# A change to a kernel

A Trainium2 kernel in Tile for eight cores. Each change is traced through the code before it is run; then its result is given, and at the end why.

## The inputs

From the reference program:

~~~python
D_MODEL = 1024
BATCH = 1
SEQ = 1024
DEPTH = 1
N_MEM = 256
DN_HEADS = 4
DN_HEAD_DIM = 128
DN_CONV = 4
DN_CHUNK = 64
SA_HEADS = 4
SA_HEAD_DIM = 64
SA_KV_RANK = 128
IDX_HEADS = 8
IDX_DIM = 64
IDX_TOPK_MAX = 256
QBLOCK = 128
MEM_HEADS = 4
MEM_HEAD_DIM = 64
DN_WIDTH = DN_HEADS * DN_HEAD_DIM
SA_WIDTH = SA_HEADS * SA_HEAD_DIM
MEM_WIDTH = MEM_HEADS * MEM_HEAD_DIM
MIX_WIDTH = DN_WIDTH + SA_WIDTH + MEM_WIDTH
IN_SPLITS = (
    DN_WIDTH, DN_WIDTH, DN_WIDTH, DN_WIDTH, DN_HEADS, DN_HEADS,
    SA_WIDTH, SA_KV_RANK, SA_WIDTH, IDX_HEADS * IDX_DIM, IDX_DIM, IDX_HEADS,
    MEM_WIDTH, MEM_WIDTH,
)
IN_WIDTH = sum(IN_SPLITS)
DEEPNORM_ALPHA = (2.0 * DEPTH) ** 0.25
DEEPNORM_BETA = (8.0 * DEPTH) ** -0.25
LN_EPS = 1e-5
RMS_EPS = 1e-6
kernel_name = 'hybrid_deltanet_dsa_memory_deepnorm'
_drawn_inputs = setup_float32
def setup_float32(seed: int = 0) -> dict:
    key = jax.random.key(0)
    ks = jax.random.split(key, 14)
    nrm = jax.random.normal
    x = nrm(ks[0], (BATCH, SEQ, D_MODEL), jnp.float32)
    mem = nrm(ks[1], (BATCH, N_MEM, D_MODEL), jnp.float32)
    w_in = nrm(ks[2], (DEPTH, D_MODEL, IN_WIDTH), jnp.float32) * D_MODEL ** -0.5
    v0 = 2 * DN_WIDTH
    w_in = w_in.at[:, :, v0:v0 + DN_WIDTH].multiply(DEEPNORM_BETA)
    conv_w = nrm(ks[3], (DEPTH, DN_CONV, 3 * DN_WIDTH), jnp.float32) * DN_CONV ** -0.5
    dn_a_log = jnp.log(jax.random.uniform(ks[4], (DEPTH, DN_HEADS), jnp.float32, 1.0, 16.0))
    dt = jnp.exp(jax.random.uniform(ks[5], (DEPTH, DN_HEADS), jnp.float32,
                                    float(np.log(1e-3)), float(np.log(1e-1))))
    dn_dt_bias = dt + jnp.log(-jnp.expm1(-dt))
    dn_norm_w = 1.0 + 0.02 * nrm(ks[6], (DEPTH, DN_HEAD_DIM), jnp.float32)
    kv_norm_w = 1.0 + 0.02 * nrm(ks[7], (DEPTH, SA_KV_RANK), jnp.float32)
    w_uk = nrm(ks[8], (DEPTH, SA_HEADS, SA_KV_RANK, SA_HEAD_DIM), jnp.float32) * SA_KV_RANK ** -0.5
    w_uv = nrm(ks[9], (DEPTH, SA_HEADS, SA_KV_RANK, SA_HEAD_DIM), jnp.float32) * (SA_KV_RANK ** -0.5 * DEEPNORM_BETA)
    w_mem_kv = nrm(ks[10], (DEPTH, D_MODEL, 2 * MEM_WIDTH), jnp.float32) * D_MODEL ** -0.5
    w_mem_kv = w_mem_kv.at[:, :, MEM_WIDTH:].multiply(DEEPNORM_BETA)
    w_out = nrm(ks[11], (DEPTH, MIX_WIDTH, D_MODEL), jnp.float32) * (MIX_WIDTH ** -0.5 * DEEPNORM_BETA)
    ln_g = 1.0 + 0.02 * nrm(ks[12], (DEPTH, D_MODEL), jnp.float32)
    ln_b = 0.02 * nrm(ks[13], (DEPTH, D_MODEL), jnp.float32)
    return {'x': x, 'mem': mem, 'w_in': w_in, 'conv_w': conv_w, 'dn_a_log': dn_a_log,
            'dn_dt_bias': dn_dt_bias, 'dn_norm_w': dn_norm_w, 'kv_norm_w': kv_norm_w,
            'w_uk': w_uk, 'w_uv': w_uv, 'w_mem_kv': w_mem_kv, 'w_out': w_out,
            'ln_g': ln_g, 'ln_b': ln_b}
def setup_float32(seed=0):
    import zlib
    import numpy as np
    out = dict(_drawn_inputs(seed))
    spreads = {}
    factors = {'mem': 6.608,
     'dn_a_log': 2.915,
     'dn_norm_w': 59.472,
     'kv_norm_w': 26.665,
     'w_uk': 2.796,
     'w_mem_kv': 5.886,
     'ln_g': 8.359,
     'ln_b': 7.939}
    for name, (base, spread) in spreads.items():
        noise = np.random.default_rng([zlib.crc32(name.encode()), seed]).standard_normal(out[name].shape)
        drawn = base * np.exp(spread * noise) if base else spread * noise
        out[name] = __import__('jax').numpy.asarray(drawn.astype(out[name].dtype))
    for name, factor in factors.items():
        out[name] = (out[name] * factor).astype(out[name].dtype)
    return out
def setup_inputs():
    return {k: jnp.asarray(v).astype(jnp.bfloat16) for k, v in setup_float32(0).items()}
~~~

## The kernel

This version passes the check below. Parts that the changes do not touch are left out, as marked.

~~~python
import math
import ml_dtypes
import numpy as np
import concourse.bass as bass
from concourse import mybir
from concourse.libnrt import PhysicalAddress, get_dma_mask_from_physical, logical_to_physical_core_id
F32 = mybir.dt.float32
BF = mybir.dt.bfloat16
FP16 = mybir.dt.float16
A = mybir.AluOpType
AF = mybir.ActivationFunctionType
AX = mybir.AxisListType
GROUPS = [list(range(8))]
ALPHA = 2.0 ** 0.25
NIT = 11
BIS_MID = 3.0
SHIFT = 2.0 ** -10
COARSE = range(1, 9)
def input_shard_spec():
    return {}
def _consts():
    i = np.arange(128)
# ... lines 23 to 30 left out
    cb = np.concatenate([ident, ones] + masks, 1).astype(ml_dtypes.bfloat16)
    maskT = np.where(i[None, :] >= i[:, None], 0.0, -1e30).astype(np.float32)
    cols = np.zeros((128, 16), np.float32)
    cols[:, 0] = 4e-6
# ... lines 35 to 40 left out
    cols[:, 5] = BIS_MID - SHIFT
    cols[:, 8:16] = np.arange(1, 9)[None]
    cf = np.concatenate([maskT, (i[None, :] >= i[:, None]).astype(np.float32), cols], 1).astype(np.float32)
    key = np.arange(1024)
    r, rem = key // 128, key % 128
# ... lines 46 to 49 left out
    k2[1, 0:1024] = kpos % 8
    k2[:, 1024:] = np.repeat(slopes, 128)[None]
    cm = np.zeros((8, 128, 1024), np.float32)
    for p in range(8):
        q = np.arange(128)
        t = (q // 64) * 512 + p * 64 + q % 64
        cm[p] = np.where(kpos[None, :] > t[:, None], -1e4, BIS_MID)
    pc = np.zeros((8, 128, 4), np.float32)
    for p in range(8):
# ... lines 59 to 61 left out
def kernel(tc, ins, outs):
    nc = tc.nc
    V, S, G, T = nc.vector, nc.scalar, nc.gpsimd, nc.tensor
# ... lines 65 to 76 left out
    def mm(tile, out_ap, lhsT, rhs, start=True, stop=True):
        ins_ = T.matmul(out_ap, lhsT=lhsT, rhs=rhs, start=start, stop=stop)
        _chain(tile, ins_)
        return ins_
    def tr(tile, out_ap, in_ap, ident):
        ins_ = T.transpose(out_ap, in_ap, ident)
        _chain(tile, ins_)
        return ins_
    NOSYNC = mybir.DependencyInfo(mybir.DependencyClass.NoSync, mybir.DependencyReason.DATA)
    SYNC = mybir.DependencyInfo(mybir.DependencyClass.Sync, mybir.DependencyReason.DATA)
    def after(a, b, kind=NOSYNC):
        tc.add_manual_dep(a.ins, b.ins.name, kind, reason="order")
    phase = {"pre": None, "members": []}
    def new_phase(name):
        pre = S.preload_act_table_set(name)
        for m in phase["members"]:
            after(pre, m)
        phase["pre"], phase["members"] = pre, []
    def act(out_ap, in_ap, func, **kw):
        ins_ = S.activation(out_ap, in_ap, func, **kw)
        if func in (AF.Ln, AF.Tanh):
            after(ins_, phase["pre"])
            phase["members"].append(ins_)
        return ins_
    def _chain(tile, ins_):
        prev = last.get(id(tile))
        if prev is not None:
            tc.add_manual_dep(
                ins_.ins, prev[1].ins.name,
                mybir.DependencyInfo(mybir.DependencyClass.NoSync, mybir.DependencyReason.DATA),
                reason="order in bank",
            )
        last[id(tile)] = (tile, ins_)
    with tc.sbuf_pool(name="sb", bufs=1) as sb, tc.psum_pool(name="pp", bufs=1) as pp:
        def st(shape, dt, name):
            return sb.tile(shape, dt, name=name)
        def ps(dt=F32, cols=None):
            cols = cols or (512 if dt == F32 else 1024)
            return pp.tile([128, cols], dt, name="ps", tag="ps", bufs=3)
        def qs(dt=F32):
            return pp.tile([128, 512 if dt == F32 else 1024], dt, name="qs", tag="qs", bufs=1)
        def big():
            return pp.tile([128, 1024], F32, name="big", tag="big", bufs=1)
# ... lines 120 to 125 left out
        xh = sb.tile([128, 4, 1024], BF, name="xh", tag="B8a", bufs=1)
# ... lines 127 to 133 left out
        wqi = sb.tile([128, 8, 512], BF, name="wqi", tag="B8b", bufs=1)
        nc.sync.dma_start(wqi[:], win[:, :, 2696:3208])
        mem = sb.tile([128, 2, 1024], BF, name="mem", tag="B4m", bufs=1)
# ... lines 137 to 145 left out
        hsc = st([128, 4], BF, "hsc")
        nc.sync.dma_start(hsc[:, 0:1], ins["dn_dt_bias"][0:1, bass.ds(h, 1)].to_broadcast([128, 1]))
        nc.sync.dma_start(hsc[:, 1:2], ins["dn_a_log"][0:1, bass.ds(h, 1)].to_broadcast([128, 1]))
        nc.sync.dma_start(hsc[:, 2:3], ins["dn_norm_w"].rearrange("o d -> d o"))
        nc.sync.dma_start(cf[:], d_cf[:])
        kvw = st([128, 128], BF, "kvw")
        nc.sync.dma_start(kvw[:], ins["kv_norm_w"][0:1, :].to_broadcast([128, 128]))
        ident = cb[:, 0:128]
        ones = cb[:, 128:256]
# ... lines 155 to 158 left out
        halfc = pc[:, 0:1]
        ident16 = st([128, 128], FP16, "ident16")
        V.tensor_copy(ident16[:], ident)
        qiT = [st([128, 4, 128], FP16, "qiT%d" % e) for e in range(2)]
        for e in range(2):
# ... lines 164 to 168 left out
        with tc.manual_schedule(engines={mybir.EngineType.PE, mybir.EngineType.DVE, mybir.EngineType.Activation}):
# ... lines 170 to 182 left out
            with tc.collective(replica_groups=GROUPS, shared_outs=[allk[:]], sems=1, stream="ag1") as cc:
                cc.remote_dma_broadcast_einops(allk[:], payk[:], remote_sem=cc.sems[0], repeat="R p f -> S p R f")
                tick = st([128, 1], F32, "tick")
                i_tick = G.memset(tick[:], 0.0)
                after(i_tick, i_payk, SYNC)
                cc.wait_inc(cc.sems[0], 16, acquire=[allk[:]])
            wcol = st([128, 8], F32, "wcol")
# ... lines 190 to 194 left out
            for j in range(8):
                V.tensor_scalar(dgs[:, j, :], ident16[:], wcol[:, j : j + 1], None, op0=A.mult)
            for u in range(2):
                p = ps()
# ... lines 199 to 204 left out
            memT = sb.tile([128, 8, 256], BF, name="memT", tag="B4c", bufs=1)
            def mem_t(t):
                p = qs(BF)
                for kt in range(8):
                    tr(p, p[:, kt * 128 : kt * 128 + 128], mem[:, t, kt * 128 : kt * 128 + 128], ident)
                V.tensor_copy(memT[:, :, t * 128 : t * 128 + 128], p[:].rearrange("p (a b) -> p a b", a=8))
            late = []
            def ld(out_ap, in_ap):
                i_ = nc.sync.dma_start(out_ap, in_ap)
                late.append(i_)
                after(i_, i_tick, SYNC)
                if len(late) > 1:
                    after(i_, late[-2])
            ld(xh[:, 2:4, :], xhv[:, 2:4, :])
            ld(xhalo[:], x[0, bass.ds(half * 509, 3), :])
            wdn = sb.tile([128, 8, 4, 128], BF, name="wdn", tag="B8c", bufs=1)
            def load_wdn(b):
                ld(wdn[:, :, b, :], w_in[0][:, bass.ds(h * 128 + 512 * b, 128)].rearrange("(kt p) n -> p kt n", p=128))
# ... lines 223 to 227 left out
            cmk = sb.tile([128, 1024], BF, name="cmk", tag="B2c", bufs=1)
# ... lines 229 to 250 left out
            wom = sb.tile([128, 4, 1024], BF, name="wom", tag="B8a", bufs=1)
            ld(wom[64:128, :, :], ins["w_out"][0, 768:1024, :].rearrange("(kt p) n -> p kt n", p=64))
            xTh = [sb.tile([128, 4, 512], BF, name="xT%d" % e, tag="B4x%d" % e, bufs=1) for e in range(2)]
            def xt(kt, sl=slice(0, 512)):
                return xTh[kt // 4][:, kt % 4, sl]
            xhT = st([128, 8, 4], BF, "xhT")
            wb2 = st([128, 8, 2], BF, "wb2")
            def x_part(t):
                for e in range(2):
                    p = ps(BF)
                    for kt in range(4):
                        tr(p, p[:, kt * 128 : kt * 128 + 128], xh[:, t, (4 * e + kt) * 128 : (4 * e + kt) * 128 + 128], ident)
                    (S.copy if e else V.tensor_copy)(xTh[e][:, :, t * 128 : t * 128 + 128], p[:, 0:512].rearrange("p (a b) -> p a b", a=4))
            def x_halo():
                p = ps(BF)
                for kt in range(8):
                    tr(p, p[:, kt * 4 : kt * 4 + 3], xhalo[:, kt * 128 : kt * 128 + 128], ident[0:3, 0:3])
                V.tensor_copy(xhT[:, :, 0:3], p[:, 0:32].rearrange("p (a b) -> p a b", a=8)[:, :, 0:3])
# ... lines 269 to 271 left out
            def gate_mm():
                gp = gt["p"] = ps()
                for n in range(4):
                    for kt in range(8):
                        mm(gp, gp[:, 2 * n : 2 * n + 2], xt(kt, slice(n * 128, n * 128 + 128)), wb2[:, kt, :], kt == 0, kt == 7)
                graw = gt["raw"] = st([128, 4, 2], F32, "graw")
                S.copy(graw[:], gp[:, 0:8].rearrange("p (a b) -> p a b", a=4))
# ... lines 279 to 283 left out
            def gate_tanh():
                act(g4[:, 0, :], gt["raw"][:, :, 0:1].rearrange("p a o -> p (a o)"), AF.Tanh, scale=0.5)
                G.tensor_scalar(btok[:], g4[:, 0, :], 1.0, 0.5, op0=A.add, op1=A.mult)
            beta = st([128, 512], BF, "beta")
            def gate_beta():
                p = ps()
                for n in range(4):
                    mm(p, p[:, n * 128 : n * 128 + 128], btok[:, n : n + 1].to_broadcast([128, 128]), ident)
                S.copy(beta[:], p[:])
            ga = g4[:, 5, :]
            def hs_prep():
                V.tensor_copy(hs[:, 0:3], hsc[:, 0:3])
                act(nA[:], hs[:, 1:2], AF.Exp)
                V.tensor_scalar(nwh[:], hs[:, 2:3], 0.5, None, op0=A.mult)
            def gate_soft():
                araw = gt["raw"][:, :, 1:2].rearrange("p a o -> p (a o)")
                act(g4[:, 1, :], araw, AF.Abs, bias=hs[:, 0:1])
                act(g4[:, 2, :], g4[:, 1, :], AF.Exp, scale=-1.0)
                act(g4[:, 3, :], g4[:, 2, :], AF.Ln, bias=col(2))
                G.tensor_scalar(g4[:, 4, :], araw, hs[:, 0:1], 0.0, op0=A.add, op1=A.max)
                G.tensor_tensor(g4[:, 4, :], g4[:, 4, :], g4[:, 3, :], op=A.add)
                G.tensor_scalar(ga, g4[:, 4, :], nA[:], -1.0, op0=A.mult, op1=A.mult)
            gcol = st([128, 4], F32, "gcol")
            E = st([128, 512], BF, "E")
# ... lines 308 to 311 left out
            def gate_cum():
                pcum = ps()
                mm(pcum, pcum[:, 0:4], triu, ga)
                S.copy(gcol[:], pcum[:, 0:4])
                grep = gt["rep"] = ps()
                for n in range(4):
                    mm(grep, grep[:, n * 128 : n * 128 + 128], g4[:, 5, n : n + 1].to_broadcast([128, 128]), triu)
            def gate_dec():
                grep = gt["rep"]
                dif = sb.tile([128, 512], F32, name="dif", tag="T2", bufs=6)
# ... lines 322 to 325 left out
                V.tensor_copy(glast[:], grep[:].rearrange("p (n t) -> p n t", n=4)[:, :, 127:128].rearrange("p n o -> p (n o)"))
                act(E[:], dif[:], AF.Exp)
                act(eg[:], grep[:], AF.Exp)
                act(gl[:], glast[:], AF.Exp)
                G.tensor_tensor(gd0[:], glast[:], gcol[:], op=A.subtract)
                act(gdec[:], gd0[:], AF.Exp)
            cd = st([128, 12, 128], BF, "cd")
            G.tensor_tensor(
                cd[:], ident.unsqueeze(1).to_broadcast([128, 12, 128]),
                cw[:].rearrange("p a b -> p (a b)").unsqueeze(2).to_broadcast([128, 12, 128]), op=A.mult)
            hp = st([128, 3, 516], BF, "hp")
            x2 = {}
            kqp = {}
            def kq_proj(b, part=None):
                if part in (None, 0):
                    kqp[b] = ps()
                p = kqp[b]
                for kt in range(8) if part is None else range(4 * part, 4 * part + 4):
                    mm(p, p[:], wdn[:, kt, b, :], xt(kt), kt == 0, kt == 7)
                if part in (None, 1):
                    S.copy(hp[:, b, 3:515], p[:])
            def kq_halo(bs, ring=ps):
                p = ring()
                for b in bs:
                    for kt in range(8):
                        mm(p, p[:, 4 * b : 4 * b + 3], wdn[:, kt, b, :], xhT[:, kt, 0:3], kt == 0, kt == 7)
                n0, n1 = bs[0], bs[-1] + 1
                src = p[:, 4 * n0 : 4 * n1].rearrange("p (a b) -> p a b", b=4)[:, :, 0:3]
                if n0 == 2:
                    S.activation(hp[:, n0:n1, 0:3], src, AF.Copy, scale=halfc)
                else:
                    V.tensor_scalar(hp[:, n0:n1, 0:3], src, halfc, None, op0=A.mult)
            cvp, cth = {}, {}
            def kq_conv_mm(b):
                py = cvp[b] = ps()
                for j in range(4):
                    mm(py, py[:], cd[:, b * 4 + j, :], hp[:, b, j : j + 512], j == 0, j == 3)
            def kq_conv_th(b):
                th = cth[b] = sb.tile([128, 512], F32, name="th", tag="T2", bufs=6)
                act(th[:], cvp[b][:], AF.Tanh, scale=0.5)
            def kq_x2(b):
                x2[b] = st([128, 512], BF, "x2%d" % b)
                V.scalar_tensor_tensor(x2[b][:], cth[b][:], 1.0, cvp[b][:], op0=A.add, op1=A.mult)
            sc = big()
            rls = {}
            def S_(i):
                j, c = i // 2, i % 2
                p = pa.tile([128, 512], F32, name="lg", tag="lg%d" % (i % 3), bufs=1) if i % 3 else qs()
                T.matmul(p[:].rearrange("p (a b) -> p a b", a=4), lhsT=qiT[j % 2][:, j // 2, :], rhs=allk[:, 4 * c : 4 * c + 4, :], start=True, stop=True)
                rl = rls[i] = sb.tile([128, 512], FP16, name="rl", tag="rl", bufs=4)
                if c == 0:
                    S.activation(rl[:], p[:], AF.Relu)
                else:
                    V.tensor_scalar(rl[:], p[:], 0.0, None, op0=A.max)
            def A_(i):
                j, c = i // 2, i % 2
                T.matmul(sc[:, 512 * c : 512 * c + 512], lhsT=dgs[:, j, :], rhs=rls[i][:], start=j == 0, stop=j == 7)
            xn = {}
            pn = {}
            def rstd(key, sq, mul, add):
                p = ps()
                for n in range(4):
                    mm(p, p[:, n : n + 1], sq[:, n * 128 : n * 128 + 128], ones[:, 0:1])
                r4 = st([128, 4], F32, "r4%s" % key)
                rb4 = pn[key] = st([128, 4], BF, "rb4%s" % key)
                if key == "o":
                    act(r4[:], p[:, 0:4], AF.Identity, scale=mul, bias=col(3))
                else:
                    V.tensor_scalar(r4[:], p[:, 0:4], mul, add, op0=A.mult, op1=A.add)
                G.tensor_tensor(rb4[:], r4[:], col(6).to_broadcast([128, 4]), op=A.pow)
            def rep_row(rb4):
                p = ps()
                for n in range(4):
                    mm(p, p[:, n * 128 : n * 128 + 128], rb4[:, n : n + 1].to_broadcast([128, 128]), ident)
                return p
            def norm_a(b):
                sq = sb.tile([128, 512], BF, name="sq", tag="sq", bufs=2)
                V.tensor_tensor(sq[:], x2[b][:], x2[b][:], op=A.mult)
                if b == 1:
                    rstd(b, sq, 1.0, 4e-6)
                else:
                    rstd(b, sq, 128.0, 128 * 4e-6)
            def norm_b(b):
                p = rep_row(pn[b])
                xn[b] = st([128, 512], BF, "xn%d" % b)
                V.tensor_tensor(xn[b][:], x2[b][:], p[:], op=A.mult)
# ... lines 412 to 414 left out
            def ck_a():
                pc_ = ckp[0] = qs()
                for kt in range(8):
                    mm(pc_, pc_[:, 0:128], xoT[:, kt, :], wc[:, kt, :], kt == 0, kt == 7)
                S.activation(cj[:], pc_[:, 0:128], AF.Square, scale=128.0 ** -0.5, accum_out=css[:, 0:1])
                G.tensor_scalar(css[:, 1:2], css[:, 0:1], 1e-6, None, op0=A.add)
                G.tensor_tensor(css[:, 2:3], css[:, 1:2], col(6), op=A.pow)
            def ck_b():
                pc_ = ckp[0]
                V.scalar_tensor_tensor(pay1[:, 128:256], pc_[:, 0:128], css[:, 2:3], kvw[:], op0=A.mult, op1=A.mult)
                pct = qs(FP16)
                tr(pct, pct[:, 0:128], pay1[:, 128:256], ident16[:])
                S.copy(pay1[:, 0:128], pct[:, 0:128])
                with tc.collective(replica_groups=GROUPS, shared_outs=[all1[:]], sems=1, stream="ag1c") as cc:
                    cc.remote_dma_broadcast_einops(all1[:], pay1[:], remote_sem=cc.sems[0], repeat="R p f -> S p R f")
                    cc.wait_inc(cc.sems[0], 16, acquire=[all1[:]])
# ... lines 431 to 473 left out
            csl = [slice(n * 128, n * 128 + 128) for n in range(4)]
            b4 = lambda ap: ap.unsqueeze(1).to_broadcast([128, 4, 128])
            v4 = lambda t: t[:].rearrange("p (a b) -> p a b", a=4)
            kq_halo([0])
            A_(8)
            S_(10)
            LT = st([128, 512], BF, "LT")
# ... lines 481 to 484 left out
            X = st([128, 512], BF, "X0")
            XT = st([128, 512], BF, "XT0")
            L1 = st([128, 512], BF, "L1")
            V.tensor_tensor(v4(L1), v4(LT), b4(lmask[0]), op=A.mult)
            V.tensor_tensor(v4(XT), b4(ident), v4(L1), op=A.subtract)
            kq_conv_mm(0)
            kq_conv_th(0)
# ... lines 492 to 494 left out
            def mask_l(lv):
                Lss[lv] = sb.tile([128, 512], BF, name="Ls", tag="Ls", bufs=6)
                (V if lv < 3 else G).tensor_tensor(v4(Lss[lv]), v4(LT), b4(lmask[lv]), op=A.mult)
            mask_l(1)
            p = ps()
# ... lines 500 to 510 left out
            def inv_a(lv, g):
                p = ps()
                for n in range(2):
                    mm(p, p[:, c2[n]], Lss[lv][:, csl[2 * g + n]], Xg[g][:, c2[n]])
                P1 = P1s[g] = sb.tile([128, 256], BF, name="P1", tag="P1%d" % g, bufs=2)
                S.activation(P1[:], p[:, 0:256], AF.Copy, scale=-1.0)
            def inv_b(lv, g):
                P1 = P1s[g]
# ... lines 519 to 522 left out
                if lv < 6:
# ... lines 524 to 527 left out
                    XX = sb.tile([128, 512], BF, name="XX", tag="Xq%d" % g, bufs=2)
# ... lines 529 to 555 left out
            mask_l(4)
            pa_pool.__exit__(None, None, None)
            pb_pool = tc.psum_pool(name="pb", bufs=1)
            pb = pb_pool.__enter__()
            def big1():
                return pb.tile([128, 1024], F32, name="big1", tag="big1", bufs=1)
# ... lines 562 to 566 left out
            scs = sb.tile([128, 1024], F32, name="scs", tag="B4a", bufs=1)
            V.scalar_tensor_tensor(scs[:], sc[:], rB, cmk[:], op0=A.mult, op1=A.add)
            sch = sb.tile([128, 1024], FP16, name="sch", tag="B2d", bufs=1)
            G.tensor_copy(sch[:], scs[:])
# ... lines 571 to 574 left out
            cjk = sb.tile([128, 1024], BF, name="cjk", tag="cjk", bufs=1)
            def bisect(k):
                m_ = mid[:, k : k + 1]
                w_ = 2.0 ** -k
                V.tensor_scalar(cjk[:], (sch if k in COARSE else scs)[:], m_, 0.0, op0=A.is_ge, op1=A.add, accum_out=cnt[:, k : k + 1])
                V.tensor_scalar(uu[:, k : k + 1], cnt[:, k : k + 1], 255.5, w_, op0=A.is_ge, op1=A.mult)
                V.scalar_tensor_tensor(mid[:, k + 1 : k + 2], uu[:, k : k + 1], -w_ / 2 + SHIFT * ((k + 1 in COARSE) - (k in COARSE)), m_, op0=A.add, op1=A.add)
            ngm = sb.tile([128, 1024], BF, name="ngm", tag="B2b", bufs=1)
            def bisect_end():
                wl = 2.0 ** -NIT
                lo, hi, rr = bis[:, 2:3], bis[:, 3:4], bis[:, 4:5]
                V.tensor_scalar(lo, mid[:, NIT : NIT + 1], -wl, None, op0=A.add)
                V.tensor_scalar(hi, mid[:, NIT : NIT + 1], wl, None, op0=A.add)
                V.tensor_scalar(uu[:, NIT : 2 * NIT], cnt[:], 255.5, -1e5, op0=A.is_ge, op1=A.mult)
                V.scalar_tensor_tensor(uu[:, NIT : 2 * NIT], cnt[:], -256.0, uu[:, NIT : 2 * NIT], op0=A.add, op1=A.add)
                V.tensor_reduce(rr, uu[:, NIT : 2 * NIT], axis=AX.X, op=A.max, negate=True)
                cand = sb.tile([128, 1024], F32, name="cand", tag="B4e", bufs=1)
                V.scalar_tensor_tensor(cand[:], scs[:], hi, scs[:], op0=A.is_lt, op1=A.mult)
                top = st([128, 24], F32, "top")
                V.max(top[:, 0:8], cand[:])
                V.scalar_tensor_tensor(top[:, 8:16], cf[:, 264:272], rr, top[:, 0:8], op0=A.is_equal, op1=A.mult, accum_out=top[:, 16:17])
                thr = bis[:, 5:6]
                V.tensor_tensor(thr, lo, top[:, 16:17], op=A.max)
                V.tensor_scalar(ngm[:], scs[:], thr, -1e30, op0=A.is_lt, op1=A.mult)
# ... lines 599 to 605 left out
            U = st([128, 512], BF, "U")
            NT = st([128, 512], BF, "NT")
            Qp = st([128, 512], BF, "Qp")
            def f_conv(js):
                for j in js:
                    mm(pv, pv[:, 512:1024], cd[:, 8 + j, :], hp[:, 2, j : j + 512], j == 0, j == 3)
            def f_vact():
                S.activation(vraw[:], pv[:, 512:1024], AF.Copy, scale=0.5)
                th = sb.tile([128, 512], F32, name="th", tag="T2", bufs=6)
                act(th[:], vraw[:], AF.Tanh)
                G.tensor_scalar(th[:], th[:], 1.0, None, op0=A.add)
                G.tensor_tensor(x2[2][:], th[:], vraw[:], op=A.mult)
                G.tensor_tensor(vbT[:], x2[2][:], beta[:], op=A.mult)
            def f_v(ks):
                for kt in ks:
                    mm(pv, pv[:, 0:512], wdn[:, kt, 2, :], xt(kt), kt == 0, kt == 7)
            def f_z(ks):
                for kt in ks:
                    mm(bz, bz[:, 0:512], wdn[:, kt, 3, :], xt(kt), kt == 0, kt == 7)
            def f_km():
                for kt in range(8):
                    mm(bz, bz[0:64, 512:768], wkv[:, kt, 0, :], memT[:, kt, :], kt == 0, kt == 7)
            def f_vm(t):
                for kt in range(8):
                    mm(bz, bz[:, 768 + 64 * t : 832 + 64 * t], memT[:, kt, t * 128 : t * 128 + 128], wkv[:, kt, 1, :], kt == 0, kt == 7)
            def f_qz(ks):
                for kt in ks:
                    mm(pr, pr[:, 0:512], wqz[:, kt, :, :].rearrange("p a b -> p (a b)"), xt(kt), kt == 0, kt == 7)
            def f_zs(ks):
                for kt in ks:
                    mm(pzs, pzs[:, 0:256], xoT[:, kt, :], wzs[:, kt, :], kt == 0, kt == 7)
            inv_a(3, 0)
            inv_a(3, 1)
            pv = big1()
            f_v([0, 1])
            bisect(0)
# ... lines 642 to 664 left out
            gdf = sb.tile([128, 512], F32, name="gdf", tag="T2", bufs=6)
            G.tensor_tensor(v4(gdf), b4(ident), gl[:].unsqueeze(2).to_broadcast([128, 4, 128]), op=A.mult)
            bisect(3)
            inv_b(5, 0)
            inv_b(5, 1)
            f_conv([0, 1, 2, 3])
            S.activation(vraw[:], pv[:, 512:1024], AF.Copy, scale=0.5)
            bz = big()
            ck_b()
            inv_a(6, 0)
            inv_a(6, 1)
            f_km()
            vth = st([128, 512], BF, "vth")
            act(vth[:], vraw[:], AF.Tanh)
            G.tensor_tensor(vbT[:], vraw[:], beta[:], op=A.mult)
            G.tensor_tensor(x2[2][:], vth[:], vbT[:], op=A.mult)
# ... lines 681 to 693 left out
            XT = XTend
            bisect(5)
            bisect(6)
            V.tensor_tensor(v4(kd), ptk[:, 512:1024].rearrange("p (a b) -> p a b", a=4), gdec[:].unsqueeze(2).to_broadcast([128, 4, 128]), op=A.mult)
            f_vm(0)
            f_vm(1)
            p = ps()
            for n in range(4):
                mm(p, p[:, csl[n]], XT[:, csl[n]], Bk[:, csl[n]])
            S.activation(Wn[:], p[:], AF.Copy, scale=-1.0)
            f_z(range(4))
            pbv = ps()
# ... lines 706 to 723 left out
            AT = st([128, 512], BF, "AT")
# ... lines 725 to 731 left out
            PQh = [sb.tile([128, 2, 1024], FP16, name="PQ%d" % e, tag="B4x%d" % e, bufs=1) for e in range(2)]
            PQ = [PQh[hh // 2][:, hh % 2, :] for hh in range(4)]
            lat = st([128, 512], FP16, "lat")
            sp_, pt_t, tp_, sm_ = {}, {}, {}, {}
            def at_s(hh):
                p = sp_[hh] = big() if hh % 2 == 0 else big1()
                for c in range(2):
                    cs = slice(512 * c, 512 * c + 512)
                    mm(p, p[:, cs].rearrange("p (a b) -> p a b", a=4), qab[:, hh * 128 : hh * 128 + 128], all1[:, 4 * c : 4 * c + 4, 0:128], True, False)
                    mm(p, p[:, cs], k2[:, 1024 + hh * 128 : 1152 + hh * 128], k2[:, cs], False, True)
            def at_max(hh):
                sm = sm_[hh] = sb.tile([128, 1024], F32, name="sm", tag="B4e" if hh % 2 else "B4a", bufs=1)
                V.tensor_tensor_reduce(sm[:], sp_[hh][:], ngm[:], -1.0, 3e38, A.add, A.min, ast[:, hh : hh + 1])
            def at_exp(hh):
                act(PQ[hh], sm_[hh][:], AF.Exp, scale=-1.0, bias=ast[:, hh : hh + 1], accum_out=ast[:, 4 + hh : 5 + hh])
            def at_t(hh, ring=None):
                if ring:
                    b_ = ring()
                    p = tp_[hh] = [b_[:, 0:512], b_[:, 512:1024]]
                else:
                    b_, p = None, [ps(), ps()]
                    tp_[hh] = [p[0][:], p[1][:]]
                for r in range(8):
                    mm(b_ or p[r // 4], p[r // 4][:, (r % 4) * 128 : (r % 4) * 128 + 128], PQ[hh][:, r * 128 : r * 128 + 128], ident16[:])
            def at_cp(hh):
                p = tp_[hh]
                PT = pt_t[hh] = sb.tile([128, 1024], FP16, name="PT", tag="PT", bufs=2)
                S.copy(PT[:, 0:512], p[0])
                V.tensor_copy(PT[:, 512:1024], p[1])
            def at_l(hh):
                for r in range(8):
                    mm(plat, plat[:, hh * 128 : hh * 128 + 128], all1[:, r, 128:256], pt_t[hh][:, r * 128 : r * 128 + 128], r == 0, r == 7)
            def at_lc(hh):
                S.activation(lat[:, hh * 128 : hh * 128 + 128], plat[:, hh * 128 : hh * 128 + 128], AF.Copy, scale=1.0 / 64)
            pmq = st([128, 4, 256], FP16, "pmq")
            pmT = st([128, 2, 512], FP16, "pmT")
            pms = {}
            def ma_s(u):
                p = pms[u] = ps()
                for t in range(2):
                    mm(p, p[:, t * 256 : t * 256 + 256], qm[0:64, (2 * u + t) * 128 : (2 * u + t) * 128 + 128], kmT[:])
            def ma_m(u):
                V.tensor_reduce(mst[:, 2 * u : 2 * u + 2], pms[u][:].rearrange("p (a b) -> p a b", a=2), axis=AX.X, op=A.max, negate=True)
            def ma_e(u):
                for t in (2 * u, 2 * u + 1):
                    act(pmq[:, t, :], pms[u][:, (t % 2) * 256 : (t % 2) * 256 + 256], AF.Exp, bias=mst[:, t : t + 1], accum_out=mst[:, 4 + t : 5 + t])
            dgm = dgs[:, 0:4, :]
            def ma_n():
                V.reciprocal(mst[:, 8:12], mst[:, 4:8])
                V.tensor_scalar(mst[:, 8:12], mst[:, 8:12], 4.0, None, op0=A.mult)
                G.tensor_tensor(dgm, b4(ident16[:]), mst[:, 8:12].unsqueeze(2).to_broadcast([128, 4, 128]), op=A.mult)
            def ma_t(u):
                p = ps()
                for t in range(4):
                    mm(p, p[:, t * 128 : t * 128 + 128], pmq[:, t, u * 128 : u * 128 + 128], dgm[:, t, :])
                (V.tensor_copy if u else S.copy)(pmT[:, u, :], p[:])
            states = [st([128, 256], BF, "sp0")]
            G.memset(states[0][:, 0:128], 0.0)
            G.tensor_copy(states[0][:, 128:256], ident)
            def scan(n):
                w_ = 256 if n < 3 else 128
                cur = states[-1]
                p = ps()
                mm(p, p[:, 0:w_], gdg[:, n, :], cur[:, 0:w_], True, False)
                mm(p, p[:, 0:w_], gdl[:, n, :], cur[:, 0:w_], False, False)
                mm(p, p[:, 0:w_], NT[:, csl[n]], cur[:, 0:w_], False, False)
                mm(p, p[:, 0:128], kd[:, csl[n]], U[:, csl[n]], False, True)
                nb = st([128, 256], BF, "sp%d" % (n + 1))
                S.copy(nb[:, 0:w_], p[:, 0:w_])
                states.append(nb)
            pqs = qs()
            def f_qs(blk):
                for kt in range(8):
                    mm(pqs, pqs[:, blk * 128 : blk * 128 + 128], wbq[:, kt, 8 + blk * 128 : 136 + blk * 128], xoT[:, kt, :], kt == 0, kt == 7)
            scan(0)
            f_qs(0)
            scan(1)
            f_qs(1)
            qsT = st([128, 256], FP16, "qsT")
            S.activation(qsT[:], pqs[:, 0:256], AF.Copy, scale=0.125)
            pwt = qs(BF)
            for hp2 in range(2):
                tr(pwt, pwt[:, hp2 * 128 : hp2 * 128 + 128], wuk[:, 2 * hp2 : 2 * hp2 + 2, :].rearrange("p a b -> p (a b)"), ident)
            bisect(9)
            scan(2)
# ... lines 817 to 819 left out
            scan(3)
            all2 = st([128, 8, 128], BF, "all2")
            with tc.collective(replica_groups=GROUPS, shared_outs=[all2[:]], sems=1, stream="ag2") as cc:
                cc.remote_dma_broadcast_einops(all2[:], states[4][:, 0:128], remote_sem=cc.sems[0], repeat="R p f -> S p R f")
                cc.wait_inc(cc.sems[0], 16, acquire=[all2[:]])
            qab = st([128, 512], FP16, "qab")
            pqa = ps()
            for hh in range(4):
                mm(pqa, pqa[:, hh * 128 : hh * 128 + 128], wukT[:, hh, :], qsT[:, (hh // 2) * 128 : (hh // 2) * 128 + 128])
            S.copy(qab[:], pqa[:])
            bisect(10)
            pr = qs()
            f_qz(range(8))
            r8 = st([128, 768], FP16, "r8")
            S.activation(r8[:, 0:512], pr[:], AF.Copy, scale=0.125)
            qm = r8
            at_s(0)
            at_s(1)
            th = sb.tile([128, 512], F32, name="th", tag="T2", bufs=6)
            act(th[:], zraw[:], AF.Tanh, scale=0.5)
            sz = st([128, 512], BF, "sz")
            G.tensor_scalar(th[:], th[:], 1.0, nwh[:], op0=A.add, op1=A.mult)
            G.tensor_tensor(sz[:], th[:], zraw[:], op=A.mult)
            pq = ps()
            for n in range(4):
                mm(pq, pq[:, csl[n]], ident, qgT[:, csl[n]], True, False)
                mm(pq, pq[:, csl[n]], Wn[:, csl[n]], AT[:, csl[n]], False, True)
            S.copy(Qp[:], pq[:])
            pzs = qs()
            f_zs(range(8))
            pgm = ps()
            for n in range(4):
                mm(pgm, pgm[:, csl[n]], states[n][:, 128:256], Qp[:, csl[n]])
            Gm = st([128, 512], BF, "Gm")
            S.copy(Gm[:], pgm[:])
            S.activation(r8[:, 512:768], pzs[:, 0:256], AF.Copy, scale=0.125)
            po = ps()
            mm(po, po[:], states[0][:, 0:128], Qp[:], True, False)
            for n in range(4):
                mm(po, po[:, csl[n]], U[:, csl[n]], AT[:, csl[n]], False, False)
                if n:
                    mm(po, po[:, csl[n]], states[n][:, 0:128], Qp[:, csl[n]], False, False)
            S0b = st([128, 128], BF, "S0b")
            bisect_end()
            V.tensor_scalar(S0b[:], all2[:, bass.ds(h * 2, 1), :].rearrange("p o f -> p (o f)"), halfc, None, op0=A.mult)
            at_max(0)
            at_max(1)
            mm(po, po[:], S0b[:], Gm[:], False, True)
            osq = st([128, 512], BF, "osq")
            at_exp(0)
            S.activation(osq[:], po[:], AF.Square)
            at_s(2)
            pay3 = st([128, 8, 64], BF, "pay3")
            all4 = st([128, 8, 64], BF, "all4")
            mst = st([128, 12], F32, "mst")
            ma_s(0)
            rstd("o", osq, 1.0 / 128, 1e-6)
            at_exp(1)
            szm = st([128, 512], BF, "szm")
            th = sb.tile([128, 512], F32, name="th", tag="T2d", bufs=2)
            act(th[64:128, :], r8[64:128, 0:512], AF.Tanh, scale=4.0)
            szs = st([128, 256], BF, "szs")
            th2 = sb.tile([128, 512], F32, name="th", tag="T2d", bufs=2)
            act(th2[:, 0:256], r8[:, 512:768], AF.Tanh, scale=4.0)
            at_max(2)
            ma_m(0)
            at_s(3)
            ot = sb.tile([128, 512], F32, name="ot", tag="T2", bufs=6)
            V.tensor_tensor(ot[:], po[:], sz[:], op=A.mult)
            at_t(0)
            ma_e(0)
            at_cp(0)
            ma_s(1)
            por = rep_row(pn["o"])
            pay2 = st([128, 8, 64], BF, "pay2")
            all3 = st([128, 8, 64], BF, "all3")
            at_max(3)
            at_exp(2)
            ma_m(1)
            V.tensor_tensor(pay2[:].rearrange("p a b -> p (a b)"), ot[:], por[:], op=A.mult)
            with tc.collective(replica_groups=GROUPS, shared_outs=[all3[:]], sems=1, stream="a2a") as cc:
                cc.remote_dma_broadcast_einops(all3[:], pay2[:], remote_sem=cc.sems[0], rearrange="R p S f -> S p R f")
                cc.wait_inc(cc.sems[0], 16, acquire=[all3[:]])
            G.tensor_scalar(th[64:128, :], th[64:128, :], 1.0, None, op0=A.add)
            G.tensor_tensor(szm[64:128, :], th[64:128, :], r8[64:128, 0:512], op=A.mult)
            ma_e(1)
            ma_n()
            G.tensor_scalar(th2[:, 0:256], th2[:, 0:256], 1.0, None, op0=A.add)
            i_szs = G.tensor_tensor(szs[:], th2[:, 0:256], r8[:, 512:768], op=A.mult)
            plat = qs()
            at_l(0)
            at_t(1)
            at_cp(1)
            at_exp(3)
            at_l(1)
            ma_t(0)
            at_t(2, big)
            ma_t(1)
            at_cp(2)
            pom = ps()
            for u in range(2):
                mm(pom, pom[64:128, :], vmt[:, u, :], pmT[:, u, :], u == 0, u == 1)
            V.tensor_tensor(pay3[64:128, :, :], pom[64:128, :].rearrange("p (a b) -> p a b", a=8), szm[64:128, :].rearrange("p (a b) -> p a b", a=8), op=A.mult)
            with tc.collective(replica_groups=GROUPS, shared_outs=[all4[64:128]], sems=1, stream="a2m") as cc:
                cc.remote_dma_broadcast_einops(all4[64:128], pay3[64:128], remote_sem=cc.sems[0], rearrange="R p S f -> S p R f")
                cc.wait_inc(cc.sems[0], 16, acquire=[all4[64:128]])
            at_t(3)
            new_phase("natural_log_exp_and_others")
            at_cp(3)
            py = big()
            for c in range(2):
                cs = slice(512 * c, 512 * c + 512)
                for hh in range(4):
                    mm(py, py[:, cs], all3[:, 2 * hh : 2 * hh + 2, :].rearrange("p a b -> p (a b)"), wo[:, hh, cs], hh == 0, False)
            at_l(2)
            at_l(3)
            for c in range(2):
                cs = slice(512 * c, 512 * c + 512)
                for hh in range(4):
                    mm(py, py[:, cs], all4[64:128, 2 * hh : 2 * hh + 2, :].rearrange("p a b -> p (a b)"), wom[64:128, hh, cs], False, False)
            S.activation(lat[:], plat[:], AF.Copy, scale=1.0 / 64)
            V.reciprocal(ast[:, 8:12], ast[:, 4:8])
            ztn = sb.tile([128, 256], F32, name="ztn", tag="T2d", bufs=2)
            V.tensor_tensor(ztn[:].rearrange("p (a b) -> p a b", a=4), szs[:].rearrange("p (a b) -> p a b", a=4), ast[:, 8:12].unsqueeze(2).to_broadcast([128, 4, 64]), op=A.mult)
            osq_ = st([128, 256], BF, "osq_")
            p = qs()
            for hh in range(4):
                mm(p, p[:, hh * 64 : hh * 64 + 64], lat[:, hh * 128 : hh * 128 + 128], wuv[:, hh, :])
            V.scalar_tensor_tensor(osq_[:], p[:, 0:256], 256.0, ztn[:], op0=A.mult, op1=A.mult)
            osT = st([128, 256], BF, "osT")
            p = qs(BF)
            for e in range(2):
                tr(p, p[:, e * 128 : e * 128 + 128], osq_[:, e * 128 : e * 128 + 128], ident)
            S.copy(osT[:], p[:, 0:256])
            for c in range(2):
                cs = slice(512 * c, 512 * c + 512)
                for hp2 in range(2):
                    mm(py, py[:, cs], osT[:, hp2 * 128 : hp2 * 128 + 128], wo[:, 4 + hp2, cs], False, hp2 == 1)
            lngb = sb.tile([128, 2, 1024], BF, name="lngb", tag="B4c", bufs=1)
            lng, lnb = lngb[:, 0, :], lngb[:, 1, :]
            ld(lng, ins["ln_g"][0:1, :].to_broadcast([128, 1024]))
            ld(lnb, ins["ln_b"][0:1, :].to_broadcast([128, 1024]))
            pb_pool.__exit__(None, None, None)
        z = sb.tile([128, 1024], F32, name="z", tag="B4a", bufs=1)
        lnc = st([128, 8], F32, "lnc")
        for c in range(2):
            cs = slice(512 * c, 512 * c + 512)
            V.scalar_tensor_tensor(z[:, cs], xo[:, cs], ALPHA, py[:, cs], op0=A.mult, op1=A.add, accum_out=lnc[:, 6 + c : 7 + c])
        V.tensor_tensor(lnc[:, 0:1], lnc[:, 6:7], lnc[:, 7:8], op=A.add)
        V.tensor_scalar(lnc[:, 1:2], lnc[:, 0:1], -1.0 / 1024, None, op0=A.mult)
        V.tensor_scalar(lnc[:, 5:6], lnc[:, 0:1], -1.0 / 32768, None, op0=A.mult)
        zj = sb.tile([128, 1024], BF, name="zj", tag="B2b", bufs=1)
        S.activation(zj[:], z[:], AF.Square, scale=1.0 / 32, bias=lnc[:, 5:6], accum_out=lnc[:, 2:3])
        act(lnc[:, 3:4], lnc[:, 2:3], AF.Ln, bias=col(4))
        act(lnc[:, 4:5], lnc[:, 3:4], AF.Exp, scale=-0.5)
        z1 = sb.tile([128, 1024], F32, name="z1", tag="B4e", bufs=1)
        V.scalar_tensor_tensor(z1[:], z[:], lnc[:, 1:2], lng, op0=A.add, op1=A.mult)
        zo = sb.tile([128, 1024], BF, name="zo", tag="B2c", bufs=1)
        for c in range(2):
            cs = slice(512 * c, 512 * c + 512)
            V.scalar_tensor_tensor(zo[:, cs], z1[:, cs], lnc[:, 4:5], lnb[:, cs], op0=A.mult, op1=A.add)
        ov = out[0].rearrange("(a r f) c -> a f r c", a=2, r=8)
        allo = [sb.tile([128, 8, 512], BF, name="allo%d" % c, tag="B8b" if c == 0 else "B8c", bufs=1) for c in range(2)]
        for c in range(2):
            after(G.memset(allo[c][:].rearrange("p a b -> p (a b)").bitcast(F32), 0.0), i_szs)
        with tc.collective(replica_groups=GROUPS, shared_outs=[allo[0][:], allo[1][:]], sems=2, stream="out") as cc:
            for arm in tc.SwitchCoreId([mybir.EngineType.Pool]):
                me = arm.logical % 8
                base = arm.logical - me
                phys = [logical_to_physical_core_id(base + r, arm.node_id_4) for r in range(8)]
                masks = [get_dma_mask_from_physical(phys[r], phys[0]) for r in range(8)]
                dst = PhysicalAddress.from_phys(phys[0], node_id=arm.node_id_4)
                total = sum(bin(m).count("1") for m in masks)
                for c in range(2):
                    cs = slice(512 * c, 512 * c + 512)
                    cc.remote_dma(allo[c][:, me, :], zo[:, cs], remote_sem=cc.sems[c], pid=dst.pnc, routing_id=dst.rid, dma_engine_mask=masks[me])
                for c in range(2):
                    if me == 0:
                        cc.wait_inc(cc.sems[c], total, acquire=[allo[c][:]])
        for c in range(2):
            cs = slice(512 * c, 512 * c + 512)
            nc.sync.dma_start(ov[0][:, :, cs], allo[c][0:64, :, :])
            nc.scalar.dma_start(ov[1][:, :, cs], allo[c][64:128, :, :])
~~~

## The check

Each version is built for the chip and then run in the instruction-level simulator with its race detector on. The run must end, and the outputs must be finite and agree with the reference within bounds. A version can fail by a data race, a semaphore race, a deadlock, NaN or inf, wrong values, a read of memory that it has not written, or a refusal by the build. The simulator fills memory that was never written with NaN and refuses most reads of bytes that still belong to an earlier tile. Tile gives a tile its slot at its first write; tiles of one tag take their slots in the order in which the code first writes them, while other ready work may be reordered; a deadlock over slots is found when the kernel is built.

## Change 1, to the kernel above

~~~diff
--- before.py
+++ after.py
@@ -779,7 +779,7 @@
             def ma_n():
                 V.reciprocal(mst[:, 8:12], mst[:, 4:8])
                 V.tensor_scalar(mst[:, 8:12], mst[:, 8:12], 4.0, None, op0=A.mult)
-                G.tensor_tensor(dgm, b4(ident16[:]), mst[:, 8:12].unsqueeze(2).to_broadcast([128, 4, 128]), op=A.mult)
+                phase["dgm"] = G.tensor_tensor(dgm, b4(ident16[:]), mst[:, 8:12].unsqueeze(2).to_broadcast([128, 4, 128]), op=A.mult)
             def ma_t(u):
                 p = ps()
                 for t in range(4):
@@ -851,8 +851,11 @@
             for n in range(4):
                 mm(pgm, pgm[:, csl[n]], states[n][:, 128:256], Qp[:, csl[n]])
             Gm = st([128, 512], BF, "Gm")
+            bisect_end()
+            at_max(0)
+            at_exp(0)
             S.copy(Gm[:], pgm[:])
-            S.activation(r8[:, 512:768], pzs[:, 0:256], AF.Copy, scale=0.125)
+            at_s(2)
             po = ps()
             mm(po, po[:], states[0][:, 0:128], Qp[:], True, False)
             for n in range(4):
@@ -860,78 +863,75 @@
                 if n:
                     mm(po, po[:, csl[n]], states[n][:, 0:128], Qp[:, csl[n]], False, False)
             S0b = st([128, 128], BF, "S0b")
-            bisect_end()
+            at_max(1)
             V.tensor_scalar(S0b[:], all2[:, bass.ds(h * 2, 1), :].rearrange("p o f -> p (o f)"), halfc, None, op0=A.mult)
-            at_max(0)
-            at_max(1)
             mm(po, po[:], S0b[:], Gm[:], False, True)
             osq = st([128, 512], BF, "osq")
-            at_exp(0)
-            S.activation(osq[:], po[:], AF.Square)
-            at_s(2)
+            at_exp(1)
             pay3 = st([128, 8, 64], BF, "pay3")
             all4 = st([128, 8, 64], BF, "all4")
             mst = st([128, 12], F32, "mst")
             ma_s(0)
+            at_s(3)
+            S.activation(osq[:], po[:], AF.Square)
+            ma_m(0)
+            at_max(2)
             rstd("o", osq, 1.0 / 128, 1e-6)
-            at_exp(1)
-            szm = st([128, 512], BF, "szm")
-            th = sb.tile([128, 512], F32, name="th", tag="T2d", bufs=2)
-            act(th[64:128, :], r8[64:128, 0:512], AF.Tanh, scale=4.0)
-            szs = st([128, 256], BF, "szs")
-            th2 = sb.tile([128, 512], F32, name="th", tag="T2d", bufs=2)
-            act(th2[:, 0:256], r8[:, 512:768], AF.Tanh, scale=4.0)
-            at_max(2)
-            ma_m(0)
-            at_s(3)
+            ma_e(0)
+            at_t(0)
+            at_exp(2)
             ot = sb.tile([128, 512], F32, name="ot", tag="T2", bufs=6)
             V.tensor_tensor(ot[:], po[:], sz[:], op=A.mult)
-            at_t(0)
-            ma_e(0)
+            ma_s(1)
             at_cp(0)
-            ma_s(1)
+            ma_m(1)
+            ma_e(1)
+            ma_n()
+            at_max(3)
+            at_exp(3)
             por = rep_row(pn["o"])
             pay2 = st([128, 8, 64], BF, "pay2")
             all3 = st([128, 8, 64], BF, "all3")
-            at_max(3)
-            at_exp(2)
-            ma_m(1)
             V.tensor_tensor(pay2[:].rearrange("p a b -> p (a b)"), ot[:], por[:], op=A.mult)
             with tc.collective(replica_groups=GROUPS, shared_outs=[all3[:]], sems=1, stream="a2a") as cc:
                 cc.remote_dma_broadcast_einops(all3[:], pay2[:], remote_sem=cc.sems[0], rearrange="R p S f -> S p R f")
                 cc.wait_inc(cc.sems[0], 16, acquire=[all3[:]])
-            G.tensor_scalar(th[64:128, :], th[64:128, :], 1.0, None, op0=A.add)
-            G.tensor_tensor(szm[64:128, :], th[64:128, :], r8[64:128, 0:512], op=A.mult)
-            ma_e(1)
-            ma_n()
-            G.tensor_scalar(th2[:, 0:256], th2[:, 0:256], 1.0, None, op0=A.add)
-            i_szs = G.tensor_tensor(szs[:], th2[:, 0:256], r8[:, 512:768], op=A.mult)
             plat = qs()
             at_l(0)
-            at_t(1)
+            at_t(1, big)
             at_cp(1)
-            at_exp(3)
+            S.activation(r8[:, 512:768], pzs[:, 0:256], AF.Copy, scale=0.125)
+            szm = st([128, 512], BF, "szm")
+            th = sb.tile([128, 512], F32, name="th", tag="T2d", bufs=2)
+            act(th[64:128, :], r8[64:128, 0:512], AF.Tanh, scale=4.0)
+            ma_t(0)
+            ma_t(1)
             at_l(1)
-            ma_t(0)
-            at_t(2, big)
-            ma_t(1)
+            at_t(2, big1)
             at_cp(2)
             pom = ps()
             for u in range(2):
                 mm(pom, pom[64:128, :], vmt[:, u, :], pmT[:, u, :], u == 0, u == 1)
+            G.tensor_scalar(th[64:128, :], th[64:128, :], 1.0, None, op0=A.add)
+            G.tensor_tensor(szm[64:128, :], th[64:128, :], r8[64:128, 0:512], op=A.mult)
             V.tensor_tensor(pay3[64:128, :, :], pom[64:128, :].rearrange("p (a b) -> p a b", a=8), szm[64:128, :].rearrange("p (a b) -> p a b", a=8), op=A.mult)
             with tc.collective(replica_groups=GROUPS, shared_outs=[all4[64:128]], sems=1, stream="a2m") as cc:
                 cc.remote_dma_broadcast_einops(all4[64:128], pay3[64:128], remote_sem=cc.sems[0], rearrange="R p S f -> S p R f")
                 cc.wait_inc(cc.sems[0], 16, acquire=[all4[64:128]])
             at_t(3)
+            szs = st([128, 256], BF, "szs")
+            th2 = sb.tile([128, 512], F32, name="th", tag="T2d", bufs=2)
+            act(th2[:, 0:256], r8[:, 512:768], AF.Tanh, scale=4.0)
+            G.tensor_scalar(th2[:, 0:256], th2[:, 0:256], 1.0, None, op0=A.add)
+            G.tensor_tensor(szs[:], th2[:, 0:256], r8[:, 512:768], op=A.mult)
+            at_cp(3)
             new_phase("natural_log_exp_and_others")
-            at_cp(3)
+            at_l(2)
             py = big()
             for c in range(2):
                 cs = slice(512 * c, 512 * c + 512)
                 for hh in range(4):
                     mm(py, py[:, cs], all3[:, 2 * hh : 2 * hh + 2, :].rearrange("p a b -> p (a b)"), wo[:, hh, cs], hh == 0, False)
-            at_l(2)
             at_l(3)
             for c in range(2):
                 cs = slice(512 * c, 512 * c + 512)
@@ -981,7 +981,7 @@
         ov = out[0].rearrange("(a r f) c -> a f r c", a=2, r=8)
         allo = [sb.tile([128, 8, 512], BF, name="allo%d" % c, tag="B8b" if c == 0 else "B8c", bufs=1) for c in range(2)]
         for c in range(2):
-            after(G.memset(allo[c][:].rearrange("p a b -> p (a b)").bitcast(F32), 0.0), i_szs)
+            after(G.memset(allo[c][:].rearrange("p a b -> p (a b)").bitcast(F32), 0.0), phase["dgm"])
         with tc.collective(replica_groups=GROUPS, shared_outs=[allo[0][:], allo[1][:]], sems=2, stream="out") as cc:
             for arm in tc.SwitchCoreId([mybir.EngineType.Pool]):
                 me = arm.logical % 8
~~~

### Trace

1. Hunks in order.
 - `ma_n` stores its G instruction in `phase["dgm"]`.
 - `bisect_end`, `at_max(0)` and `at_exp(0)` move before `S.copy(Gm...)`. The `pzs` read into `r8[:, 512:768]` leaves this place and `at_s(2)` takes it.
 - `at_max(1)` precedes the `S0b` write. `at_exp(1)`, `at_s(3)`, `osq`, `ma_m(0)`, `at_max(2)`, `ma_e(0)`, `at_t(0)`, `at_exp(2)`, `ma_s(1)`, `at_cp(0)`, `ma_m(1)`, `ma_e(1)`, `ma_n`, `at_max(3)`, `at_exp(3)` are reordered: tags ps, big, big1, B4a, B4e.
 - After `plat = qs()`: `at_l(0)`, `at_t(1, big)`, `at_cp(1)`, then the `pzs` read. `at_t(2)` uses `big1`.
 - The szm and szs work moves later, and `at_cp(3)` and `at_l(2)` are shifted around `new_phase` and `py`.
 - The `allo` memsets are ordered behind `phase["dgm"]`.

2. Does the early `bisect_end` miss an input? `bisect(10)` is written above it, so `cnt` and `mid` are complete on the DVE. `at_s(0)` and `at_s(1)` precede too. `sm` for hh=0 takes B4a, the slot of `scs`, whose last reader is the `ngm` line inside `bisect_end`. `sm` for hh=1 takes B4e after `cand`. Both are in DVE order, so this part advances.

3. Do the score tiles advance? `at_s(2)` takes big after `at_max(0)` reads `sp_[0]`. `at_s(3)` takes big1 after `at_max(1)`. Neither `at_max` needs a later PE instruction. `sm` for hh=2 follows `at_exp(0)`, and for hh=3 follows `at_exp(1)`; both exps are earlier on ACT. The final `po` matmul needs `S0b` (DVE, after `at_max(1)`) and `Gm` (ACT, after `at_exp(0)`), both reachable.

4. The ps ring has three slots. At `rstd("o")` the live tiles are `po`, `pms[0]` and the rstd tile; `pq` and `pgm` have been drained by `Qp` and `Gm`. `at_t(0)` needs two slots. The rstd tile frees at the `r4` Identity and `pms[0]` at `ma_e(0)`; both come before `at_exp(2)` on ACT. `ma_s(1)` takes the slot of `po` once `ot` is computed, ahead of `at_cp(0)` on DVE. `rep_row(pn["o"])` takes a slot that `at_cp(0)` or `ma_e(1)` drains. No cycle arises here.

5. `ma_n` on DVE waits for `ma_e(1)` on ACT, which waits for `ma_m(1)`, placed earlier on DVE, and follows the ACT half of `at_cp(0)`. It completes. `phase["dgm"]` is set there, and `new_phase` rewrites only `pre` and `members`, so the key exists at the memsets.

6. The qs ring has one slot (`tag="qs", bufs=1`). Its order is `pr`, `pzs`, `plat`; `big`, `big1` and `ps` do not touch it. `f_zs(range(8))` fills `pzs`. Its only reader, `S.activation(r8[:, 512:768], pzs[:, 0:256], ...)`, now stands after `at_cp(1)`. Who frees the slot for `plat`, first written by `at_l(0)`? A slot is released only after all accessors of its tile, so that late ACT read must run.

7. What stands before that read? The block is inside `tc.manual_schedule(engines={...PE, ...DVE, ...Activation})`, so PE and ACT keep the written order.
 - ACT order: `at_exp(3)`, `S.copy(PT[:, 0:512], p[0])` of `at_cp(1)`, then the `pzs` read.
 - That copy reads the big tile written by the PE in `at_t(1, big)`.
 - PE order: `rep_row` matmuls, `at_l(0)` (eight matmuls, r=0..7, first write of `plat` at r=0), then `at_t(1, big)`.

8. The chain closes: `at_l(0)`, r=0, waits for the `pzs` release; the release waits for the ACT read; the read is queued behind the ACT copy of `at_cp(1)`; the copy needs `at_t(1)`; `at_t(1)` is behind `at_l(0)` on PE. Could DVE or G break it? Neither reads `pzs` nor writes the big tile of hh=1. Could PE run `at_t(1)` early? Not here: `tc.manual_schedule` keeps PE in the written order when the kernel is built; the chip's PE queue (the Trainium skill, "TensorE: Matmul & The Clock Gate": it pulls only LDWEIGHTS ahead and keeps matmuls in program order) does not decide this. In the previous text the `pzs` read preceded `po`, long before `plat`.

9. Remaining places. `at_t(2, big1)` follows `at_max(3)`. PT has two slots: `at_cp(2)` needs `at_l(0)`, and `at_cp(3)` needs `at_l(1)`, each earlier on PE. `py = big()` needs `at_cp(1)`, earlier. T2d holds `th` and `th2`; `ztn` follows the `szm` reads. `r8[:, 512:768]` is written before the `th2` Tanh and the szs product read it. Both Tanh calls precede the new `new_phase`. No second fault shows. The left-out `_consts`, `gate_dec` and `inv_b` lines do not bear on this ring.

10. Weighing: the only fault found is the cycle over the single qs slot. It holds on every schedule that keeps the written PE and ACT orders, and it would be met while slots are assigned, before any value is computed. The forecast is a deadlock, found at build.

Verdict before the run: it deadlocks (chance of passing: 4 in 100).

### Result

The version deadlocked.

~~~text
concourse.bass_interp.DeadlockException: Deadlock detected!
Tile qs_1284 (needed by I-1285, InstMatmult from kernel.py::78) is waiting for a slot of tag 'qs' (without tag= or offset=, a tile's tag is its name) of pool 'pp' (bufs=1); all of that tag's slots are held by qs_1165.
If the tiles on a line above must be live at the same time, raise bufs= for their tag or give some of them another tag.
Core 0, ins I-1286, InstMatmult from kernel.py::78 deadlocked waiting for instruction I-1285, InstMatmult from kernel.py::78 to start in instruction I-1286
Core 0, ins I-1287, InstMatmult from kernel.py::78 deadlocked waiting for instruction I-1286, InstMatmult from kernel.py::78 to start in instruction I-1287
Core 0, ins I-1296, InstMatmult from kernel.py::78 deadlocked waiting for instruction I-1295, InstMatmult from concourse/kernels/
~~~

## Trying a fix

Steps 6 to 8 found this fault: `qs_1284` is `plat`, I-1285 the first matmul of `at_l(0)`, and `qs_1165` is `pzs`, held until the ACT read that change 1 put after `at_cp(1)`. That read must precede the copies of `at_cp(1)`. The message's last line is cut.

~~~diff
--- before.py
+++ after.py
@@ -897,9 +897,9 @@
                 cc.remote_dma_broadcast_einops(all3[:], pay2[:], remote_sem=cc.sems[0], rearrange="R p S f -> S p R f")
                 cc.wait_inc(cc.sems[0], 16, acquire=[all3[:]])
+            S.activation(r8[:, 512:768], pzs[:, 0:256], AF.Copy, scale=0.125)
             plat = qs()
             at_l(0)
             at_t(1, big)
             at_cp(1)
-            S.activation(r8[:, 512:768], pzs[:, 0:256], AF.Copy, scale=0.125)
             szm = st([128, 512], BF, "szm")
             th = sb.tile([128, 512], F32, name="th", tag="T2d", bufs=2)
~~~

The `pzs` read now follows `at_exp(3)` on ACT, and nothing before it there needs `at_l(0)` or a later matmul, so the qs slot frees for `plat`. No tile or byte is added, and `r8[:, 512:768]` is still written before the `th2` Tanh. A hidden fault could lie in the ps ring or in the earlier `allo` memsets; the printed readers of big, big1, PT and T2d all come early enough, so a pass is likely. Chance of passing: 88 in 100.

The patched version passed the check.

The pass confirms that reading `pzs` before `at_l(0)` removes the slot cycle and that no further fault stops this check; the patched version was not run on a chip. The patch cures the fault. It gives up only the read's place behind `at_cp(1)`: `at_l(0)` now waits for that read and the Activation work before it. Right after `S.copy(Gm[:], pgm[:])` is another place for the read.

## Why change 1 failed

The rule comes from the code and the message: with `bufs=1`, the next tile's first write waits for every access of the tile before it, and `tc.manual_schedule` keeps PE and Activation in written order. Before the change, the `pzs` read stood just after `S.copy(Gm[:], pgm[:])`, where it needed only the `pzs` matmuls and earlier Activation work, so nothing ahead of it waited on `plat`.

On a chip. The build stops while the instructions are being ordered, so no program exists and nothing reaches a chip.

The trace in hindsight. The forecast of a deadlock was right. Step 8 decided it, and step 6 had named the one-slot ring. Step 9 named no second fault, and the patched version, in which only the `pzs` read moved, passed. That settles for this check the questions of steps 2 to 5 and 9 about the other rings and the moved blocks taken together.

To carry over. When a change moves the last read of a tile in a `bufs=1` tag later on an engine with fixed order, check that nothing ahead of that read depends on the first write of the tag's next tile or on work queued behind that write.
